# A change to a kernel

A Trainium2 kernel in Tile. Each change is traced through the code before it is run; then its result is given, and at the end why.

## The inputs

From the reference program:

~~~python
D_MODEL = 1024
BATCH = 1
SEQ = 1024
DEPTH = 1
CHUNK = 64
S5_WIDTH = 512
S5_GROUP = 16
S5_GROUPS = S5_WIDTH // S5_GROUP
S5_STATE = 64
CONV_WIDTH = 512
CONV_K = 3
ATTN_HEADS = 8
HEAD_DIM = 64
ATTN_WIDTH = ATTN_HEADS * HEAD_DIM
Q_BLOCK = 128
N_BRANCH = 3
MIX_WIDTH = S5_WIDTH + CONV_WIDTH + ATTN_WIDTH
D_FF = 4 * D_MODEL
IN_WIDTH = S5_WIDTH + 3 * CONV_WIDTH + 3 * ATTN_WIDTH + ATTN_HEADS + N_BRANCH * D_MODEL
EPS = 1e-6
NEG_INF = -1e30
kernel_name = "hybrid_s5_shortconv_fox_gated_encoder"
_drawn_inputs = setup_inputs
def setup_inputs(seed: int = 0) -> dict:
    key = jax.random.key(seed)
    ks = jax.random.split(key, 24)
    f32 = jnp.float32
    nrm = lambda k, shape, s: (jax.random.normal(k, shape, f32) * s)
    G, P, H = S5_GROUPS, S5_STATE, S5_GROUP
    x = jax.random.normal(ks[0], (BATCH, SEQ, D_MODEL), f32)
    g_pre_mix = 1.0 + nrm(ks[1], (DEPTH, D_MODEL), 0.05)
    w_in = nrm(ks[2], (DEPTH, D_MODEL, IN_WIDTH), D_MODEL ** -0.5)
    b_gate = nrm(ks[3], (DEPTH, N_BRANCH * D_MODEL), 0.01)
    n_idx = jnp.arange(P, dtype=f32)
    s5_a_re = -0.5 + nrm(ks[4], (DEPTH, G, P), 0.01)
    s5_a_im = math.pi * n_idx + nrm(ks[5], (DEPTH, G, P), 0.01)
    s5_log_dt = jax.random.uniform(ks[6], (DEPTH, G), f32, math.log(1e-3), math.log(1e-1))
    s5_b_re = nrm(ks[7], (DEPTH, G, P, H), (2.0 * H) ** -0.5)
    s5_b_im = nrm(ks[8], (DEPTH, G, P, H), (2.0 * H) ** -0.5)
    s5_c_re = nrm(ks[9], (DEPTH, G, H, P), (2.0 * P) ** -0.5)
    s5_c_im = nrm(ks[10], (DEPTH, G, H, P), (2.0 * P) ** -0.5)
    s5_d = nrm(ks[11], (DEPTH, G, H), 1.0)
    s5_w_glu = nrm(ks[12], (DEPTH, G, H, H), H ** -0.5)
    conv_w = nrm(ks[13], (DEPTH, CONV_K, CONV_WIDTH), CONV_K ** -0.5)
    fox_b_f = jnp.linspace(1.0, 6.0, ATTN_HEADS, dtype=f32)[None, :] + nrm(ks[14], (DEPTH, ATTN_HEADS), 0.1)
    w_branch = nrm(ks[15], (DEPTH, MIX_WIDTH, D_MODEL), S5_WIDTH ** -0.5)
    w_out = nrm(ks[16], (DEPTH, D_MODEL, D_MODEL), D_MODEL ** -0.5)
    g_post_mix = 1.0 + nrm(ks[17], (DEPTH, D_MODEL), 0.05)
    g_pre_mlp = 1.0 + nrm(ks[18], (DEPTH, D_MODEL), 0.05)
    w_ff1 = nrm(ks[19], (DEPTH, D_MODEL, D_FF), D_MODEL ** -0.5)
    w_ff2 = nrm(ks[20], (DEPTH, D_FF, D_MODEL), D_FF ** -0.5)
    g_post_mlp = 1.0 + nrm(ks[21], (DEPTH, D_MODEL), 0.05)
    return {"x": x, "g_pre_mix": g_pre_mix, "w_in": w_in, "b_gate": b_gate,
            "s5_a_re": s5_a_re, "s5_a_im": s5_a_im, "s5_log_dt": s5_log_dt,
            "s5_b_re": s5_b_re, "s5_b_im": s5_b_im, "s5_c_re": s5_c_re, "s5_c_im": s5_c_im,
            "s5_d": s5_d, "s5_w_glu": s5_w_glu, "conv_w": conv_w, "fox_b_f": fox_b_f,
            "w_branch": w_branch, "w_out": w_out, "g_post_mix": g_post_mix,
            "g_pre_mlp": g_pre_mlp, "w_ff1": w_ff1, "w_ff2": w_ff2, "g_post_mlp": g_post_mlp}
def setup_inputs(seed=0):
    import zlib
    import numpy as np
    out = dict(_drawn_inputs(seed))
    spreads = {}
    factors = {'b_gate': 8.0,
     's5_a_re': 64.0,
     's5_a_im': 29.84,
     's5_log_dt': 30.536,
     's5_b_re': 42.16,
     's5_b_im': 42.232,
     's5_c_re': 41.728,
     's5_c_im': 41.92}
    for name, (base, spread) in spreads.items():
        noise = np.random.default_rng([zlib.crc32(name.encode()), seed]).standard_normal(out[name].shape)
        drawn = base * np.exp(spread * noise) if base else spread * noise
        out[name] = __import__('jax').numpy.asarray(drawn.astype(out[name].dtype))
    for name, factor in factors.items():
        out[name] = (out[name] * factor).astype(out[name].dtype)
    return out
~~~

## The kernel

This version passes the check below. Parts that the changes do not touch are left out, as marked.

~~~python
import heapq
import math
from collections import deque
from contextlib import ExitStack, nullcontext
import concourse.bass as bass
import concourse.tile as tile
from concourse import mybir
from concourse.masks import make_identity
from concourse._compat import with_exitstack
F = mybir.dt.float32
R = mybir.dt.float32r
BF = mybir.dt.bfloat16
# ... lines 13 to 17 left out
P = 128
L = 1024
D = 1024
NT = L // P
KT = D // P
HALF = 512
# ... lines 24 to 32 left out
def hybrid_layer(ctx, tc, a, out, dbg=None):
    nc = tc.nc
    act, dve, pool, pe, sp = nc.scalar, nc.vector, nc.gpsimd, nc.tensor, nc.sync
    def pool_(name, bufs=1, **kw):
        if kw.get("space") != DRAM:
            kw["reuse_waits"] = "tile"
# ... lines 39 to 41 left out
    big = ctx.enter_context(pool_("big"))
    ws = ctx.enter_context(pool_("ws"))
    def ctile(shape, name, dt=F):
        return cst.tile(shape, dt, name=name, tag=name)
# ... lines 46 to 56 left out
    def split(hi, lo, src, scale=1.0, eng=None):
        act.activation(hi, src, AF.Copy, scale=scale)
# ... lines 59 to 73 left out
    clk = [0.0]
# ... lines 75 to 77 left out
    def spawn(gen, delay=0.0):
        heapq.heappush(events, (clk[0] + delay, seq[0], gen))
        seq[0] += 1
    def poll():
        while events and events[0][0] <= clk[0]:
            _, _, gen = heapq.heappop(events)
            d = next(gen, None)
            if d is not None:
                spawn(gen, d)
# ... lines 87 to 95 left out
    def mm(o, l, r, start, stop, cost):
        pe.matmul(o, l, r, start=start, stop=stop)
        clk[0] += cost
    def transp(o, i, idn):
        pe.transpose(o, i, idn)
        clk[0] += 0.107
    def dexp(o, x, pl, shape, nm):
        xc = pl.tile(shape, F, name=nm + "xc", tag=nm + "xc")
        nf = pl.tile(shape, F, name=nm + "nf", tag=nm + "nf")
        p = pl.tile(shape, F, name=nm + "p", tag=nm + "p")
        n2 = pl.tile(shape, I32, name=nm + "n2", tag=nm + "n2")
# ... lines 107 to 145 left out
    x1_s = [drm.tile([P, D], F, name=f"x1_s{j}", tag=f"x1_s{j}") for j in range(NT)]
    BP = ("P1", "P2", "P5", "P6", "P3", "P7", "P4")
    a_s = {m: [drm.tile([P, 4, HALF], F, name=f"a_{m}{j}", tag=f"a_{m}{j}") for j in range(4)]
           for m in ("P1", "P2", "P4")}
    ASUM = {"P5": 0, "P6": 1, "P7": 2, "P3": 3}
    as_s = [drm.tile([P, 4, 4, HALF], F, name=f"as_{j}", tag=f"as_{j}") for j in range(4)]
# ... lines 152 to 160 stand in the diff
    def wraw(src_ap, shape, name):
        raw = ws.tile([P] + shape, F, name=name, tag="raw", bufs=2)
        sp.dma_start(raw, src_ap)
        return raw
    def wsplit(raw, shape, name, eng=None):
        hi = ws.tile([P] + shape, R, name=name + "H", tag="wH", bufs=3)
        lo = ws.tile([P] + shape, R, name=name + "L", tag="wL", bufs=3)
        split(hi, lo, raw, eng=eng)
        return hi, lo
    def mm3(ps, wh, wl, xh, xl, start, stop):
        c = 0.000417 * xh.shape[-1]
        mm(ps, wh, xh, start, False, c)
        mm(ps, wh, xl, False, False, c)
        mm(ps, wl, xh, False, stop, c)
# ... lines 175 to 177 left out
    class Raw:
        def __init__(self, name, parts):
            self.name, self.parts, self.t = name, parts, None
        def get(self):
            if self.t is None:
                n = sum(w for _, w in self.parts)
                self.t = ws.tile([P, KT, n], F, name="r_" + self.name, tag="raw", bufs=2)
                o = 0
                for c0, w in self.parts:
                    sp.dma_start(self.t[:, :, o:o + w], w_in_k[:, :, c0:c0 + w])
                    o += w
            return self.t
    class Tile_:
        def __init__(self, raw, off, name, cons, ready=None):
            self.raw, self.off, self.name, self.cons, self.ready = raw, off, name, cons, ready
            self.w = None
        def split(self, eng=None):
            if self.w is None:
                r = self.raw.get()
# ... lines 197 to 201 left out
    def tiles(name, parts, n, cons, ready=None):
        raw = Raw(name, parts)
        return [Tile_(raw, i * P, f"{name}_{i}", cons(i), ready) for i in range(n)]
    def proj(tl, th):
        wh, wl = tl.split()
        ps = pp.tile([P, HALF], F, name=f"p_{tl.name}{th}", tag="pj", bufs=2)
        for kt in range(KT):
            mm3(ps, wh[:, kt, :], wl[:, kt, :], hts(0, th, kt), hts(1, th, kt), kt == 0, kt == KT - 1)
# ... lines 210 to 215 stand in the diff
            if nxt is None and not todo:
                yield DONE
                continue
            cur = nxt if nxt is not None else todo.popleft()
            cur.split()
            nxt = todo.popleft() if todo else None
            if nxt is not None:
                nxt.raw.get()
                if cur.name in ahead_of:
                    ahead_of[cur.name].get()
                elif todo:
                    todo[0].raw.get()
            while cur.ready is not None and not cur.ready():
                if not events:
# ... lines 230 to 239 stand in the diff
    xn_es = ExitStack()
    xp = xn_es.enter_context(pool_("xp"))
    xt = []
    def load_x(t):
        x_t = xp.tile([P, D], F, name=f"x{t}", tag="x", bufs=8)
        sp.dma_start(x_t, a["x"][t * P:(t + 1) * P, :])
        xt.append(x_t)
    def u_cons(j):
        def f(th, ps):
            if th == 0:
                uts[j] = up.tile([P, T, NC], F, name=f"ut{j}", tag="ut", bufs=3)
            act.activation(uts[j][:, :, th * 64:(th + 1) * 64], ps.rearrange("p (c s) -> p s c", s=T), AF.Copy)
# ... lines 252 to 263 left out
    ut_tiles[0].raw.get()
    ut_tiles[1].raw.get()
# ... lines 266 to 274 left out
    def x_square(t):
        jk = xp.tile([P, D], F, name=f"xj{t}", tag="xj", bufs=2)
        act.activation(jk, xt[t], AF.Square, accum_out=xsq[:, t:t + 1])
    def x_rs(t0, n, eng=None):
        sl = slice(t0, t0 + n)
        rsqrt1(xrs[:, sl], xsq[:, sl], xtm[:, sl], eng)
    def x_diag(t):
        dgs[t] = xp.tile([P, P], F, name=f"dg{t}", tag="dg", bufs=4)
        if t == 3:
            act.activation(dgs[t], ident, AF.Copy, scale=xrs[:, t:t + 1])
# ... lines 285 to 288 left out
        if (th, kt) not in pxs:
# ... lines 290 to 302 left out
        ps = x_bank(th, kt)
        hi, lo = hts(0, th, kt), hts(1, th, kt)
        act.activation(hi, ps, AF.Copy, scale=gcol[:, kt:kt + 1])
# ... lines 306 to 321 left out
        for kt in range(KT):
# ... lines 323 to 335 left out
        for kt in range(KT):
# ... lines 337 to 343 left out
        for th, js in ((0, (0, 1, 2)), (1, (0, 1, 2)), (0, (3,)), (1, (3,))):
# ... lines 345 to 356 left out
    while 0 not in uts or xn_es._exit_callbacks:
# ... lines 358 to 361 left out
    def st(name, shape=(P, G), dt=F, pl=None):
        return (pl or s5).tile(list(shape), dt, name=name, tag=name)
# ... lines 364 to 404 left out
    def s5_params():
# ... lines 406 to 458 left out
        cs = st("cs", pl=pr_)
# ... lines 460 to 566 left out
    SY = 1
    TRI = {}
    def s5_tables(j):
        gs = slice(8 * j, 8 * j + 8)
        def q4(name, tag, shape=(P, 8, P), **kw):
            return s5w.tile(list(shape), F, name=f"{name}{j}", tag=tag, **kw)
# ... lines 573 to 590 left out
    def s5_quarter(j):
        gs = slice(8 * j, 8 * j + 8)
        def q4(name, tag, shape=(P, 8, P), **kw):
            return s5w.tile(list(shape), F, name=f"{name}{j}", tag=tag, **kw)
# ... lines 595 to 608 left out
        yield SY * (3.9 if j else 15.0)
        tt(Bt, Bt, Bx, ADD)
        yield SY * 2.4
        Mi = q4("Mi", "D")
# ... lines 613 to 615 left out
        act.activation(Mi, pm, AF.Copy)
        CA = q4("CA", "E", (P, 8, T + 1, H))
        Cx = q4("Cx", "F", (P, 8, T + 1, H))
        for tau in range(T + 1):
            e1 = prr2[:, tau, gs].unsqueeze(2).to_broadcast([P, 8, H])
# ... lines 621 to 627 stand in the diff
        for g in range(8):
            mm(pk[0:H, g, :], Bb[:, 8 * j + g, :],
                      CA[:, g, 0:T, :].rearrange("p t h -> p (t h)"), True, True, 0.214)
        Kq = q4("Kq", "Z", (H, 8, P))
        act.activation(Kq, pk[0:H], AF.Copy)
# ... lines 633 to 642 left out
        yield SY * 1.3 if j else PX
        px = pp.tile([P, 8, P], F, name=f"px{j}", tag="s", bufs=2)
        for g in range(8):
            mm(px[:, g, :], Mi[:, g, :], U[:, g, :], True, True, 0.214)
# ... lines 647 to 652 left out
        yield SY * 2.6
# ... lines 654 to 657 left out
        Zs = q4("Zs", "D")
        act.activation(Zs[0:64], Z[64:128], AF.Copy)
        act.activation(Zs[64:128], Z[0:64], AF.Copy)
        yield SY * 2.6
        S = q4("S", "S")
        nv = P - 1
        dve.memset(S[:, :, 0:1], 0.0)
# ... lines 665 to 671 stand in the diff
                      S[:, g, :], True, False, 0.214)
            mm(py[:, g, :], Wi[:, g, :], U[:, g, :], False, True, 0.214)
        G1 = q4("G1", "Z")
        act.activation(G1, py, AF.Square)
# ... lines 676 to 679 left out
        for b in range(2):
            bs = slice(4 * b, 4 * b + 4)
            stt(gq[:, bs].rearrange("p g c -> p (g c)"), G1[:, bs].rearrange("p g c -> p (g c)"), 1.0,
                py[:, bs].rearrange("p g c -> p (g c)"), ADD, MUL)
        yield SY * (6.5 if j else 10.0)
        pz = pp.tile([P, 8, P], F, name=f"pz{j}", tag="s", bufs=2)
        for g in range(8):
            mm(pz[:, g, :], BD[:, g].rearrange("p t h -> p (t h)"), gq[:, g, :],
# ... lines 688 to 695 left out
        yield SY * 2.6
# ... lines 697 to 699 left out
    def conv_cons(which, j):
        def f(th, ps):
            sl = slice(th * HALF, (th + 1) * HALF)
            if which == "x":
                if th == 0:
                    cvt["xs"] = cv.tile([P, L], F, name=f"xs{j}", tag="xs", bufs=3)
                act.activation(cvt["xs"][:, sl], ps, AF.Copy)
            elif which == "c":
# ... lines 708 to 711 left out
                act.activation(vp[:, 2 + th * HALF:2 + (th + 1) * HALF], ps, AF.Copy)
# ... lines 713 to 718 left out
            else:
                if th == 0:
                    cvt["bs"] = cv.tile([P, L], F, name=f"bs{j}", tag="xs", bufs=3)
                act.activation(cvt["bs"][:, sl], ps, AF.Copy)
# ... lines 723 to 728 left out
        for which, c0 in (("x", C_X), ("c", C_C), ("b", C_B)):
# ... lines 730 to 757 left out
    for grp in (1, 0):
        n = 264 if grp else 256
        raw = wv_raw[grp].get()
        wh = vc.tile([P, KT, n], R, name=f"wvH{grp}", tag="wvH", bufs=2)
        wl = vc.tile([P, KT, n], R, name=f"wvL{grp}", tag="wvL", bufs=2)
        wv[grp] = (raw, wh, wl, n)
    zf = vc.tile([P, NT, 8], F, name="zf", tag="zf")
    def v_group(grp):
        raw, wh, wl, n = wv[grp]
        V = vt.tile([P, NT, 4, P], R, name=f"V{grp}", tag="V", bufs=2)
        Vt[grp] = V
        for t in range(NT):
            ps = pp.tile([P, HALF], F, name=f"pv{grp}{t}", tag="pj", bufs=2)
            c0 = (t % 4) * P
            for kt in range(KT):
                xh = hts(0, t // 4, kt)[:, c0:c0 + P]
                xl = hts(1, t // 4, kt)[:, c0:c0 + P]
# ... lines 775 to 880 left out
    def request_qk(hp):
        tl = tiles(f"q{hp}", [(C_Q + hp * P, P), (C_K + hp * P, P)], 2, qk_cons(hp),
                   ready=lambda: sdone.get(hp - 1, False))
        todo.extendleft(reversed(tl))
    def attention():
        units = [(hp, e, qb) for hp in range(4) for e in range(2) for qb in range(NT)]
        yc, PT, Pms = {}, {}, {}
        def scores(u):
            hp, e, qb = u
# ... lines 890 to 897 left out
            for c in range(nch):
                ks = slice(c * cw, c * cw + mw)
                last = c == nch - 1
                mm(ps[:, c, 0:mw], Q1[:, qs], K1[:, ks], True, False, 0.000417 * mw)
                mm(ps[:, c, 0:mw], Q2[0:68, qs], K2[0:68, ks], False, not last, 0.000417 * mw)
                if last:
                    mm(ps[:, c, cw - P:cw], identb, maskb, False, True, 0.06)
# ... lines 905 to 907 left out
            Pm = Pms[u] = at.tile([P, L], F, name=f"P{h}{qb}", tag="P", bufs=3)
# ... lines 909 to 913 left out
        def trans(u, k0):
            hp, e, qb = u
            h = 2 * hp + e
            jp = qb // 2
            if qb % 2 == 0 and k0 == 0:
                PT[u[:2], jp] = [at.tile([P, NT, 256], R, name=f"PT{hl}_{h}{jp}", tag=f"PT{hl}") for hl in range(2)]
            PTs = PT[u[:2], jp]
            qo = (qb % 2) * P
            kn = min(4, qb + 1 - k0)
            pt = pp.tile([P, 4, P], F, name=f"pt{h}{qb}{k0}", tag="tp", bufs=1)
            for k in range(kn):
                transp(pt[:, k, :], Pms[u][:, (k0 + k) * P:(k0 + k + 1) * P], ident)
            split(PTs[0][:, k0:k0 + kn, qo:qo + P], PTs[1][:, k0:k0 + kn, qo:qo + P], pt[:, 0:kn, :])
        def av_(u):
            hp, e, qb = u
            h = 2 * hp + e
            jp = qb // 2
            V = Vt[h // 4]
# ... lines 932 to 934 left out
            for kb in range(nk):
                lhs = V[:, kb, h % 4, :]
                q0 = P if kb == nk - 1 else 0
                mm(av[:, q0:], lhs, PTs[1][:, kb, q0:], kb == 0, False, 0.107)
                mm(av[:, q0:], lhs, PTs[0][:, kb, q0:], False, kb == nk - 1, 0.107)
            lo = at.tile([64, 256], F, name=f"lo{h}{jp}", tag="lo")
            act.activation(lo, av[64:128], AF.Copy)
            if e == 0 and jp == 0:
                yc[hp] = at.tile([P, L], F, name=f"yc{hp}", tag="yc", bufs=2)
            tt(yc[hp][64 * e:64 * e + 64, jp * 256:(jp + 1) * 256], av[0:64], lo, ADD)
            if e == 1 and jp == 3:
                act.dma_start(yc_s[hp], yc[hp])
        def tail(u):
            trans(u, 0)
            if u[2] >= 4:
                yield FILL_B
                trans(u, 4)
            if u[2] % 2 == 1:
# ... lines 953 to 958 stand in the diff
                if hp == 0:
                    request_qk(0)
# ... lines 961 to 974 stand in the diff
        yield 1.0
    FILL_A, FILL_B = 1.1, 0.6
    def w2_sums():
        w2_p = a["w_ff2"].rearrange("(i k p) e -> p i k e", p=P, k=2)
        yield 4.0
        for i in range(16):
# ... lines 981 to 990 left out
            for m, src in (("P5", b11), ("P6", t2), ("P7", b12), ("P4", b21)):
                sp.dma_start(t_s[m][i // 4][:, i % 4], src)
            yield 3.0
    with tc.manual_schedule(engines={mybir.EngineType.SP}):
        spawn(attention())
        spawn(w2_sums())
        run_with(ps_)
    es3.close()
    ext = ctx.enter_context(pool_("ext"))
    def ext8(name, shape):
        return ext.tile(shape, R, name=name, tag="e8", bufs=6)
    def y_load(th, b):
# ... lines 1003 to 1009 stand in the diff
            raw = ws.tile([P, 4, HALF], F, name=f"yr{th}{b}", tag="raw", bufs=2)
        for ct in range(4):
            if b == 0:
                sp.dma_start(raw[:, ct, :].rearrange("p (t c) -> p t c", t=T),
                             src[ct].rearrange("p (t c) -> p t c", t=T)[:, :, th * 64:(th + 1) * 64])
            else:
# ... lines 1016 to 1022 stand in the diff
                      yl[:, ct, :].rearrange("p (c t) -> p c t", t=T),
                      raw[:, ct, :].rearrange("p (t c) -> p c t", t=T))
        else:
            split(yh, yl, raw)
        return yh, yl
    def mps(name, shape=(P, HALF)):
        return mp.tile(list(shape), F, name=name, tag="m", bufs=8)
    def row(name, shape=(P, D)):
        return lt.tile(list(shape), F, name=name, tag="row", bufs=3)
    def small(name):
        return lt.tile([P, 1], F, name=name, tag="sm", bufs=6)
    def gvec(src, name):
        g = lt.tile([P, D], F, name=name, tag="g", bufs=2)
        sp.dma_start(g, src.partition_broadcast(P))
        return g
    accs = {}
    def rms_scale(src, jk, name):
        sq, rs, tm = small(name + "q"), small(name + "r"), small(name + "t")
        act.activation(jk, src, AF.Square, accum_out=sq)
# ... lines 1042 to 1059 stand in the diff
            seq_[i].split()
            for k in (1, 2):
                if i + k < len(seq_):
                    seq_[i + k].load()
            need = len(seq_[i].cuts)
            for k in (1, 2):
                if i + k < len(seq_):
                    need += len(seq_[i + k].cuts)
                    if k == 1 or need <= 3:
                        seq_[i + k].split()
            if i + 3 < len(seq_) and need <= 3:
                seq_[i + 3].load()
            for _ in seq_[i].run(seq_[i].w):
                poll()
            poll()
    FULL = slice(None)
    wb_k = a["w_branch"].rearrange("(b ct p) d -> b p ct d", b=3, p=P)
    wo_k = a["w_out"].rearrange("(kt p) e -> p kt e", p=P)
    w1_k = a["w_ff1"].rearrange("(kt p) f -> p kt f", p=P)
    w2_k = a["w_ff2"].rearrange("(ft p) e -> p ft e", p=P)
    yT, mT, h2 = {}, {}, {}
    macc, mac1 = {}, {}
    open_m = [0]
    def merged(hi, lo, m):
        open_m[0] += 1
        yield 2.0
        split(hi, lo, m, scale=0.5)
        open_m[0] -= 1
    def merge_item(th, dp, b):
# ... lines 1089 to 1098 stand in the diff
                    macc[d] = maccs[dp // 2][:, dp % 2 * 2 + d]
                else:
                    if b == 0:
                        mac1[dp, d] = mg.tile([P, HALF], F, name=f"ma{th}{dp}{d}", tag="ma", bufs=4)
                    macc[d] = mac1[dp, d]
            yh, yl = yT[th, b]
            for d in range(2):
                dt_ = 2 * dp + d
                if early:
                    if dp == 2:
                        ps = pp.tile([P, HALF], F, name=f"pb{th}{dt_}{b}", tag=("tp", "av")[d], bufs=1)
                    elif dp == 3:
                        ps = pp.tile([P, 2, HALF], F, name=f"pb{th}{dt_}{b}", tag="s", bufs=2)[:, 0]
                    else:
                        ps = pp.tile([P, HALF], F, name=f"pb{th}{dt_}{b}", tag="pj", bufs=2)
                    if dp < 2:
                        gt = gp.tile([P, HALF], F, name=f"gl{th}{dt_}{b}", tag="gt", bufs=2)
                    else:
                        gt = glate[0][:, dt_ - 4]
                else:
                    gt = mg.tile([P, HALF], F, name=f"gl{th}{dt_}{b}", tag="gl", bufs=4)
                    ps = mps(f"pb{th}{dt_}{b}")
                if not early or dp < 2:
                    sp.dma_start(gt, gt_s[b * 8 + dt_][:, sl])
                ds_ = slice(d * P, (d + 1) * P)
                for ct in range(4):
                    mm3(ps, wh[:, ct, ds_], wl[:, ct, ds_], yh[:, ct, :], yl[:, ct, :], ct == 0, ct == 3)
                if b == 0:
                    stt(macc[d], gt, 1.0, ps, ADD, MUL)
                else:
                    stt(ps, gt, 1.0, ps, ADD, MUL)
                    tt(macc[d], macc[d], ps, ADD)
# ... lines 1131 to 1169 stand in the diff
        yield 1.5
        hr = jk = None
        if not th:
            hr = jk = row(f"hr{t}")
        else:
            jk = r2.tile([P, D], F, name=f"jk{t}", tag="tm", bufs=2)
        rs = rms_scale(acc, jk, f"n1_{t}")
        yield 5.0
        with first():
            stt(acc, acc, rs, mixg[0], MUL, MUL)
            tt(acc, acc, xr_, ADD, dve if th else pool)
        yield 2.5 if th else 5.0
        if th:
            jk = r2.tile([P, D], F, name=f"jl{t}", tag="tm", bufs=2)
        with first():
            rs2 = rms_scale(acc, jk, f"n2_{t}")
        act.dma_start(x1_s[t], acc)
        yield 5.0
        if th:
            hr = r2.tile([P, D], F, name=f"hr{t}", tag="hr", bufs=2)
        with first():
            stt(hr, acc, rs2, mixg[1], MUL, MUL)
# ... lines 1192 to 1199 stand in the diff
            for k in range(4):
                kt = kh * 4 + k
                transp(pt[:, k, :], hr[:, kt * P:(kt + 1) * P], ident)
# ... lines 1203 to 1208 stand in the diff
            act.activation(tk["B11"][:, :, cs], pts[0], AF.Copy)
            tt(tk["D"][:, :, cs], pts[1], tk["B11"][:, :, cs], SUB)
        else:
# ... lines 1212 to 1218 stand in the diff
            act.activation(tb[:, 0], b12, AF.Copy)
            act.activation(tk["B22", 0][:, :, cs], b22, AF.Copy)
            tt(tb[:, 1], b12, tk["B11"][:, :, cs], SUB)
            tt(tm[:, 0], b22, tb[:, 1], SUB)
            tt(tb[:, 0], b22, tb[:, 0], SUB)
            tt(tm[:, 1], tk["D"][:, :, cs], tb[:, 0], SUB)
            tt(tk["B22", 1][:, :, cs], b22, tk["B22", 0].bitcast(F)[:, :, cs], SUB)
# ... lines 1226 to 1241 stand in the diff
        if where is None:
            return [wsplit(raw[:, 2 * i:2 * i + 2, :], [2, HALF], f"wo{kc}{e}_{i}") for i in range(2)]
        h, l = [where(f"wo{n}{kc}{e}", [P, 4, HALF]) for n in "HL"]
        for i in range(2):
# ... lines 1246 to 1273 stand in the diff
    def w1_load(i):
        if i not in raws:
            raws[i] = ws.tile([P, KT, 256], F, name=f"w1r{i}", tag="raw", bufs=2)
            sp.dma_start(raws[i], w1_k[:, :, i * 256:(i + 1) * 256])
        return raws[i]
    def prod(name, w, c, xh, xl):
        ps = mps(name)
        wh, wl = w
        for k in range(4):
            mm3(ps, wh[:, c + k, :], wl[:, c + k, :], xh[:, k, :], xl[:, k, :], k == 0, k == 3)
# ... lines 1284 to 1286 left out
    def defer(k, fn):
        due.append((stage[0] + k, fn))
    def run_due():
        while due and due[0][0] <= stage[0]:
            due.pop(0)[1]()
    def put_a(i, m, c):
        act.activation(c, c, AF.Relu)
        act.activation(c, c, AF.Square)
        if m is not None:
            act.dma_start(a_s[m][i // 4][:, i % 4], c)
    def cov_load(i):
        if i % 2 == 0:
            n = min(2, KC - i)
            raws["c"] = ws.tile([P, n, KT, P], F, name=f"w1h{i}", tag="raw", bufs=2)
# ... lines 1301 to 1303 left out
    class Pair:
        def __init__(self, i):
            self.i = i
        def prep_a(self):
            i = self.i
            if i < KC:
                raw = cov_load(i)
            else:
                raw = w1_load(i)[:, :, 0:P]
            with tc.high_priority():
                self.wa = wsplit(raw, [KT, P], f"wa{i}")
        def prep_b1(self):
# ... lines 1316 to 1319 left out
            s_ = self.s = r2.tile([P, 2, 4, P], F, name=f"s12_{i}", tag="hr", bufs=2)
# ... lines 1321 to 1323 left out
        def prep_b2(self):
            i = self.i
            raw = w1_load(i)
            s_ = r2.tile([P, 2, 4, P], F, name=f"s34_{i}", tag="tm", bufs=2)
# ... lines 1328 to 1344 left out
            o = lt.tile([P, 2, HALF], F, name=f"o11_{i}", tag="row", bufs=3)
# ... lines 1346 to 1359 left out
            o = lt.tile([P, HALF], F, name=f"o11_{i}", tag="row", bufs=3)
# ... lines 1361 to 1365 left out
            self.u = lt.tile([P, 2, HALF], F, name=f"u_{i}", tag="row", bufs=3)
# ... lines 1367 to 1377 left out
        def run_b2(self):
            i = self.i
            p7 = prod(f"P7_{i}", self.wb2, 0, tk["T3", 0], tk["T3", 1])
# ... lines 1381 to 1384 left out
            p3 = prod(f"P3_{i}", self.wb2, 4, tk["B22", 0], tk["B22", 1])
# ... lines 1386 to 1395 left out
        def run_b3(self):
            i = self.i
            p4 = prod(f"P4_{i}", self.wb3, 0, tk["T4", 0], tk["T4", 1])
# ... lines 1399 to 1402 left out
    def ff1_early(p, nxt):
        p[0].run_p1()
        nxt[0]()
# ... lines 1406 to 1409 left out
        nxt[1]()
# ... lines 1411 to 1413 left out
    def ff1_stages(ps_):
        A = lambda p: [(p.prep_a, p.run_a)]
# ... lines 1416 to 1426 left out
    w2_q = a["w_ff2"].rearrange("(i k p) e -> k p i e", p=P, k=2)
    WHOLE = {"P1": (0, 0), "P2": (1, 0), "P3": (1, 1)}
    NX = 8
    XS_ = [(m, c) for m in BP for c in range(NX)]
    xs_t = {}
    sl_t, pst = {}, {}
    def x_load(n):
        m, c = XS_[n]
        pl, kw = ((big, dict(tag="t8", bufs=8)) if n // 4 % 3 != 1 else (ext, dict(tag="e8", bufs=6)))
        t = xs_t[n] = pl.tile([P, 2, 2, HALF], F, name=f"x{n}", **kw)
        k0 = 2 * (c % 2)
        if m in ASUM:
            sp.dma_start(t[:, :, 0], as_s[c // 2][:, k0:k0 + 2, ASUM[m]])
        else:
            sp.dma_start(t[:, :, 0], a_s[m][c // 2][:, k0:k0 + 2])
        if m in WHOLE:
            k, e = WHOLE[m]
            sp.dma_start(t[:, :, 1], w2_q[k][:, 2 * c:2 * c + 2, e * HALF:(e + 1) * HALF])
        else:
            sp.dma_start(t[:, :, 1], t_s[m][c // 2][:, k0:k0 + 2])
    SL = [(m, k) for m in BP for k in range(16)]
    NS = 8
    def slice_prep(n):
# ... lines 1450 to 1452 left out
        if r < 3:
            h = ws.tile([P, 2, HALF], R, name=f"sh{n}", tag="wH", bufs=3)
            l = ws.tile([P, 2, HALF], R, name=f"sl{n}", tag="wL", bufs=3)
        else:
            if r < 5:
                t = ws.tile([P, 2, 2, HALF], R, name=f"st{n}", tag="raw", bufs=2)
            else:
                t = fa.tile([P, 2, 2, HALF], R, name=f"st{n}", tag="st", bufs=3)
            h, l = t[:, 0], t[:, 1]
        split(h, l, xs_t[n // 2][:, n % 2])
        sl_t[n] = (h, l)
    XL = 8
    TAIL = 8
    LA = 4
    def slice_run(n):
        m, k = SL[n]
        last = m == "P4" and k >= 16 - TAIL
        if k == 0:
            for t in range(4):
                pst[t] = mps(f"{m}f{t}")
        if last and k < 15:
            return
        for t in range(4):
            for kk in (range(16 - TAIL, 16) if last else (k,)):
                h, l = sl_t[n - k + kk]
                x = slice(t * P, (t + 1) * P)
                mm(pst[t], h[:, 0, x], h[:, 1], kk == 0, False, 0.214)
                mm(pst[t], h[:, 0, x], l[:, 1], False, False, 0.214)
                mm(pst[t], l[:, 0, x], h[:, 1], False, kk == 15, 0.214)
            if k == 15:
                evac(m, t, pst[t])
        if last and m == "P4":
# ... lines 1485 to 1487 left out
    def evac(m, t, ps):
# ... lines 1489 to 1491 left out
        if m == "P1":
            act.activation(x[1], ps, AF.Copy)
        elif m == "P2":
            tt(x[0], ps, x[1], ADD)
            fin_sq(t, 0, x[0])
        elif m == "P5":
            act.activation(x[2], ps, AF.Copy)
        elif m == "P6":
# ... lines 1500 to 1502 left out
        elif m == "P3":
# ... lines 1504 to 1506 left out
        elif m == "P7":
# ... lines 1508 to 1511 left out
        elif m == "P4":
            tt(x[1], ps, x[1], ADD)
            fin_sq(t + 4, 0, x[1])
    def load_x1(t):
        if t % 2 == 0:
            fx["x", t // 2] = ext.tile([P, 2, D], F, name=f"fx{t}", tag="e8", bufs=6)
            for j in range(2):
                sp.dma_start(fx["x", t // 2][:, j], x1_s[t + j])
    def fin_sq(t, e, src):
        if "g" not in fx:
            fx["g"] = fa.tile([P, D], F, name="gfin", tag="gfin")
            fx["s"] = fa.tile([P, NT, 2], F, name="fq", tag="fq")
            sp.dma_start(fx["g"], a["g_post_mlp"].partition_broadcast(P))
        jk = fa.tile([P, HALF], F, name=f"fjk{t}{e}", tag="fjk", bufs=2)
        act.activation(jk, src, AF.Square, accum_out=fx["s"][:, t, e:e + 1])
        tt(src, src, fx["g"][:, e * HALF:(e + 1) * HALF], MUL, pool)
    FG = ((0, 1), (2, 3), (4,), (5,), (6,), (7,))
    cs_ = {}
    def final(t, c0, c1):
        cs_[t] = c0, c1
# ... lines 1532 to 1535 left out
        s1, rs, tm = (fa.tile([P, n], F, name=f"f{k}{t}", tag=f"fs{t}{k}") for k in range(3))
        sq = fx["s"][:, grp[0]:t + 1]
        tt(s1, sq[:, :, 0], sq[:, :, 1], ADD)
        rsqrt1(rs, s1, tm)
        for i, t in enumerate(grp):
            r = rs[:, i:i + 1]
            for e, c in enumerate(cs_[t]):
                es = slice(e * HALF, (e + 1) * HALF)
                xr_ = fx["x", t // 2][:, t % 2, es]
                if e and t < NT - 1:
                    act.activation(c, c, AF.Copy, scale=r)
                    tt(c, c, xr_, ADD, pool)
                else:
                    stt(c, c, r, xr_, MUL, ADD)
                sp.dma_start(out[t * P:(t + 1) * P, es], c)
    def new_acc(ts_, pl):
# ... lines 1552 to 1560 stand in the diff
    while True:
        more = next(ps_) is not DONE
        if raw is None and not todo:
            raw = y_load(0, 0)
            left = 32
# ... lines 1566 to 1575 stand in the diff
    run_items(mga[:1], mga[1:])
    glate.append(ext.tile([P, 4, HALF], F, name="glate", tag="e8", bufs=6))
# ... lines 1578 to 1587 stand in the diff
    lt_es = ExitStack()
    lt = lt_es.enter_context(pool_("lt"))
# ... lines 1590 to 1606 stand in the diff
    run_items(mg1[10:11], mg1[11:])
    W[1, 0] = wo_block(1, 0, None)
    run_items(mg1[11:])
    W[1, 1] = wo_block(1, 1, ext8)
    while open_m[0]:
# ... lines 1612 to 1623 stand in the diff
        nxt = [p.prep_a for p in pairs[i + 2:i + 4]] if i + 2 < KC else [s_[0] for s_ in stages[:AH]]
        for _ in ff1_early(pairs[i:i + 2], nxt):
            poll()
    settle()
    for n, (_, run) in enumerate(stages):
# ... lines 1629 to 1636 left out
        elif to_end == 1:
            for k in range(2):
                slice_prep(k)
        for _ in run():
            poll()
        poll()
    while due:
# ... lines 1644 to 1653 left out
    for n in range(len(SL)):
        while ahead < min(len(SL), n + LA + 1):
# ... lines 1656 to 1668 left out
def kernel(**inputs):
# ... lines 1670 to 1674 left out
    for name in _INS:
        v = np.ascontiguousarray(np.asarray(inputs[name])[0])
        arrays[f"in_{name}"] = v
        aps[name] = nc.dram_tensor(f"in_{name}", v.shape, mybir.dt.from_np(v.dtype), kind="ExternalInput").ap()
    out = nc.dram_tensor("out_0", (L, D), F, kind="ExternalOutput").ap()
# ... lines 1680 to 1683 left out
~~~

## The check

Each version is built for the chip and then run in the instruction-level simulator with its race detector on. The run must end, and the outputs must be finite and agree with the reference within bounds. A version can fail by a data race, a semaphore race, a deadlock, NaN or inf, wrong values, a read of memory that it has not written, or a refusal by the build. The simulator fills memory that was never written with NaN and refuses most reads of bytes that still belong to an earlier tile. Tile gives a tile its slot at its first write; tiles of one tag take their slots in the order in which the code first writes them, while other ready work may be reordered; a deadlock over slots is found when the kernel is built.

## Change 1, to the kernel above

~~~diff
--- before.py
+++ after.py
@@ -152,9 +152,9 @@
     t_s = {m: [drm.tile([P, 4, HALF], F, name=f"t_{m}{j}", tag=f"t_{m}{j}") for j in range(4)]
            for m in ("P5", "P6", "P7", "P4")}
     cum_s = drm.tile([4, 8, L], F, name="cum_s", tag="cum_s")
-    def big8(name, shape):
-        return big.tile(shape, R, name=name, tag="t8", bufs=8)
-    hT = {(hl, th, kh): big8(f"hT{hl}{th}{kh}", [P, 4, HALF])
+    def big8(name, shape, ring, dt=R):
+        return big.tile(shape, dt, name=name, tag=f"t{ring}", bufs=4)
+    hT = {(hl, th, kh): big8(f"hT{hl}{th}{kh}", [P, 4, HALF], th)
           for th in range(2) for kh in range(2) for hl in range(2)}
     def hts(hl, th, kt):
         return hT[hl, th, kt // 4][:, kt % 4, :]
@@ -210,6 +210,7 @@
             if kt == KT - 1:
                 tl.cons(th, ps)
             yield
+    ahead_us = [0.0]
     def proj_stream():
         nxt = None
         while True:
@@ -230,10 +231,12 @@
                     raise RuntimeError("stuck")
                 clk[0] = max(clk[0], events[0][0])
                 poll()
+            late = nxt is not None and nxt.ready is not None and nxt.raw is not cur.raw
             for th in range(2):
                 for kt, _ in enumerate(proj(cur, th)):
-                    if nxt is not None and (th, kt) == (0, 5):
+                    if nxt is not None and (th, kt) == ((1, 0) if late else (0, 5)):
                         nxt.split()
+                    ahead_us[0] = 0.64 * (15 - 8 * th - kt + 16 * (nxt is not None))
                     yield
     up_es = ExitStack()
     up = up_es.enter_context(pool_("up", side="right"))
@@ -621,7 +624,7 @@
             e2 = pii2[:, tau, gs].unsqueeze(2).to_broadcast([P, 8, H])
             tt(CA[:, :, tau, :], C1t[:, gs, :], e1, MUL)
             tt(Cx[:, :, tau, :], C2t[:, gs, :], e2, MUL, pool)
-        yield SY * (3.9 if j else 13.0)
+        yield SY * (13.0, 3.9, 3.9, 1.5)[j]
         tt(CA, CA, Cx, ADD)
         yield SY * 2.4
         pk = pp.tile([P, 8, P], F, name=f"pk{j}", tag="s", bufs=2)
@@ -665,7 +668,7 @@
         tt(S[:, :, 1:P], Z[:, :, 0:nv], TR[:, :, 0:nv], MUL)
         tt(Zs[:, :, 0:nv], Zs[:, :, 0:nv], TI[:, :, 0:nv], MUL)
         tt(S[:, :, 1:P], S[:, :, 1:P], Zs[:, :, 0:nv], SUB)
-        yield SY * 15.0
+        yield SY * (11.0 if j == 3 else 15.0)
         py = pp.tile([P, 8, P], F, name=f"py{j}", tag="s", bufs=2)
         for g in range(8):
             mm(py[:, g, :], CA[:, g, 1:T + 1, :].rearrange("p t h -> p (t h)"),
@@ -953,6 +956,7 @@
                 yield FILL_B
                 av_(u)
         prev = None
+        dur, asked, t0 = {}, {}, 0.0
         for n, u in enumerate(units):
             hp = u[0]
             if n % 16 == 0:
@@ -961,14 +965,20 @@
                 while not sdone.get(("qk", hp)):
                     yield 1.3
                 yield 4.0
+                t0 = clk[0]
             scores(u)
             if n % 16 == 15:
                 sdone[hp] = True
             yield FILL_A
             if prev is not None:
                 yield from tail(prev)
-            if n % 16 == 12 and hp < 3:
+            k = n % 16
+            if k < 8:
+                dur[k] = clk[0] - t0
+            elif hp < 3 and not asked.get(hp) and (k == 15 or ahead_us[0] >= sum(dur[q] for q in range(k - 7, 7))):
+                asked[hp] = True
                 request_qk(hp + 1)
+            t0 = clk[0]
             prev = u
         yield 3.0
         yield from tail(prev)
@@ -1003,7 +1013,7 @@
         sl = slice(th * HALF, (th + 1) * HALF)
         src = (ya_s, yb_s, yc_s)[b]
         if th:
-            raw = big.tile([P, 4, HALF], F, name=f"yr{th}{b}", tag="t8", bufs=8)
+            raw = big8(f"yr{th}{b}", [P, 4, HALF], 0, F)
         elif b == 2:
             raw = ext.tile([P, 4, HALF], F, name=f"yr{th}{b}", tag="e8", bufs=6)
         else:
@@ -1016,7 +1026,8 @@
                 sp.dma_start(raw[:, ct, :], src[ct][:, sl])
         return raw
     def y_split(th, b, raw, y=None, cts=range(4)):
-        yh, yl = y or [(ext8 if th or b else big8)(f"y{n}{th}{b}", [P, 4, HALF]) for n in "HL"]
+        yh, yl = y or [ext8(f"y{n}{th}{b}", [P, 4, HALF]) if th or b else big8(f"y{n}{th}{b}", [P, 4, HALF], 0)
+                         for n in "HL"]
         if b == 0:
             for ct in cts:
                 split(yh[:, ct, :].rearrange("p (c t) -> p c t", t=T),
@@ -1042,18 +1053,27 @@
         rsqrt1(rs, sq, tm, pool)
         return rs
     class Item:
-        def __init__(self, name, src, shape, cuts, run):
-            self.name, self.src, self.shape, self.cuts, self.run = name, src, shape, cuts, run
-            self.raw = self.w = None
+        def __init__(self, name, shape, cuts, run):
+            self.name, self.shape, self.cuts, self.run = name, shape, cuts, run
+            self.raw = self.w = self.two = None
         def load(self):
             if self.raw is None:
-                self.raw = ws.tile([P] + self.shape, F, name="r_" + self.name, tag="raw", bufs=2)
-                sp.dma_start(self.raw, self.src)
+                self.raw = self.two.half(self)
         def split(self):
             self.load()
             if self.w is None:
                 with tc.high_priority():
                     self.w = [wsplit(self.raw[ix], shp, f"{self.name}_{i}") for i, (ix, shp) in enumerate(self.cuts)]
+    class Two:
+        def __init__(self, i0, i1, src):
+            self.of, self.src, self.t = (i0, i1), src, None
+            i0.two = i1.two = self
+        def half(self, item):
+            if self.t is None:
+                self.t = ws.tile([P, 4, HALF], F, name="r_" + self.of[0].name, tag="raw", bufs=2)
+                sp.dma_start(self.t, self.src)
+            k = self.of.index(item)
+            return self.t[:, :, 256 * k:256 * k + 256]
     def run_items(items, tail=()):
         seq_ = list(items) + list(tail)
         for i in range(len(items)):
@@ -1089,10 +1109,10 @@
         def run(w):
             wh, wl = w[0]
             sl = slice(th * HALF, (th + 1) * HALF)
-            if dp == 0 and b == (0 if th else 1):
+            if dp == 0 and b == 2:
                 for kh in range(2):
                     for hl in range(2):
-                        mT[hl, th, kh] = big8(f"m{hl}{th}{kh}", [P, 4, HALF])
+                        mT[hl, th, kh] = big8(f"m{hl}{th}{kh}", [P, 4, HALF], 1 - th)
             early = th == 0 and b == 0
             for d in range(2):
                 if th == 0:
@@ -1131,39 +1151,16 @@
                 if b == 2:
                     spawn(merged(mT[0, th, dt_ // 4][:, dt_ % 4, :], mT[1, th, dt_ // 4][:, dt_ % 4, :], macc[d]))
                 yield
-        return Item(f"wb{th}{dp}{b}", wb_k[b][:, :, dp * 256:(dp + 1) * 256], [4, 256],
-                    [((FULL,), [4, 256])], run)
+        return Item(f"wb{th}{dp}{b}", [4, 256], [((FULL,), [4, 256])], run)
     glate = []
-    wps = {}
-    def rows_item(name, src_k, k0, e, toks, lhs, after=None):
-        def run(w):
-            for t in toks:
-                if k0 == 0:
-                    wps[t, e] = mps(f"{name}p{t}")
-                ps = wps[t, e]
-                for k in range(4):
-                    wh, wl = w[k // 2]
-                    xh, xl = lhs(t, k)
-                    mm(ps, xh, wh[:, k % 2, :], k0 + k == 0, False, 0.214)
-                    mm(ps, xh, wl[:, k % 2, :], False, False, 0.214)
-                    mm(ps, xl, wh[:, k % 2, :], False, k0 + k == 7, 0.214)
-                if k0:
-                    act.activation(accs[t][:, e * HALF:(e + 1) * HALF], ps, AF.Copy)
-                if after is not None:
-                    after(t)
-                yield
-        return Item(name, src_k[:, k0:k0 + 4, e * HALF:(e + 1) * HALF], [4, HALF],
-                    [((FULL, slice(2 * i, 2 * i + 2), FULL), [2, HALF]) for i in range(2)], run)
     mixg = []
     def mix(t):
         th = t // 4
         first = tc.high_priority if th else nullcontext
+        while t in (2, 3) and t - 2 not in turned:
+            yield 1.0
         if not mixg:
             mixg.extend([gvec(a["g_post_mix"], "gpost"), gvec(a["g_pre_mlp"], "gmlp")])
-        if t == 0:
-            for kh in range(2):
-                for hl in range(2):
-                    h2[hl, kh] = big8(f"h2{hl}{kh}", [P, 4, HALF])
         acc = accs[t]
         xr_ = row(f"xr{t}")
         sp.dma_start(xr_, a["x"][t * P:(t + 1) * P, :])
@@ -1192,8 +1189,12 @@
         c0 = (t % 4) * P
         cs = slice(c0, c0 + P)
         yield 5.0
-        while th and not (wo_done and clk[0] >= wo_done[0] + 8.0 * (t - 4)):
+        while not (len(wo_done) > th and clk[0] >= wo_done[th] + (8.0 if th else 6.0) * (t % 4)):
             yield 1.0
+        if t == 0:
+            for kh in range(2):
+                for hl in range(2):
+                    h2[hl, kh] = big8(f"h2{hl}{kh}", [P, 4, HALF], 1)
         pts = []
         for kh in range(2):
             pt = mps(f"pth{t}{kh}", (P, 4, P))
@@ -1203,6 +1204,7 @@
             pts.append(pt)
             if not th:
                 split(h2[0, kh][:, :, cs], h2[1, kh][:, :, cs], pt)
+        turned.add(t)
         if not th:
             if t == 0:
                 tk["B11"], tk["D"] = [lt.tile([P, 4, HALF], F, name=n, tag="sa", bufs=2) for n in ("b11f", "bdf")]
@@ -1212,7 +1214,7 @@
             for n in ("T2", "T1", "B22", "T3", "T4"):
                 if (n, 0) not in tk:
                     for hl in range(2):
-                        tk[n, hl] = (ext8 if n in EXTK else big8)(f"{n}{hl}", [P, 4, HALF])
+                        tk[n, hl] = ext8(f"{n}{hl}", [P, 4, HALF]) if n in EXTK else big8(f"{n}{hl}", [P, 4, HALF], 0)
             b12, b22 = pts
             tm = r2.tile([P, 2, 4, P], F, name=f"tm{t}", tag="tm", bufs=2)
             tb = lt.tile([P, 2, 4, P], F, name=f"tb{t}", tag="row", bufs=3)
@@ -1226,16 +1228,9 @@
             for n, src in (("T2", tm[:, 0]), ("T1", tb[:, 1]), ("T3", tb[:, 0]), ("T4", tm[:, 1])):
                 act.activation(tk[n, 0][:, :, cs], src, AF.Copy)
                 tt(tk[n, 1][:, :, cs], src, tk[n, 0].bitcast(F)[:, :, cs], SUB)
-    tk = {}
+    tk, turned = {}, set()
     EXTK = ("B22", "T1", "T2")
     KC = 8
-    def wo_item(th, kc, e):
-        def lhs(t, k):
-            c0 = (t % 4) * P
-            return mT[0, th, kc][:, k, c0:c0 + P], mT[1, th, kc][:, k, c0:c0 + P]
-        last = kc == 1 and e == 1
-        return rows_item(f"wo{th}{kc}{e}", wo_k, 4 * kc, e, range(4 * th, 4 * th + 4), lhs,
-                         (lambda t: spawn(mix(t), 17.0 * (t % 4))) if last else None)
     def wo_block(kc, e, where):
         raw = ws.tile([P, 4, HALF], F, name=f"woR{kc}{e}", tag="raw", bufs=2)
         sp.dma_start(raw, wo_k[:, 4 * kc:4 * kc + 4, e * HALF:(e + 1) * HALF])
@@ -1246,28 +1241,32 @@
             sl = slice(2 * i, 2 * i + 2)
             split(h[:, sl, :], l[:, sl, :], raw[:, sl, :])
         return [(h[:, 2 * i:2 * i + 2, :], l[:, 2 * i:2 * i + 2, :]) for i in range(2)]
-    def wo_second(W):
-        for t in range(4, 8):
+    def wo_all(W):
+        order = [(t, e, kc) for kc in range(2) for t in range(2) for e in range(2)]
+        order += [(t, e, kc) for t in range(2, 8) for e in range(2) for kc in range(2)]
+        ps = {}
+        for t, e, kc in order:
+            th = t // 4
             cs = slice((t % 4) * P, (t % 4 + 1) * P)
-            ps = {}
-            for e, kc in (((0, 0), (1, 0), (0, 1), (1, 1)) if t == 4 else
-                          ((0, 0), (0, 1), (1, 0), (1, 1)) if t < 7 else ((1, 0), (1, 1), (0, 0), (0, 1))):
-                if kc == 0:
-                    ps[e] = mps(f"wl{t}{e}")
-                for k in range(4):
-                    wh, wl = [w[:, k % 2, :] for w in W[kc, e][k // 2]]
-                    xh, xl = mT[0, 1, kc][:, k, cs], mT[1, 1, kc][:, k, cs]
-                    mm(ps[e], xh, wh, kc == 0 and k == 0, False, 0.214)
-                    mm(ps[e], xh, wl, False, False, 0.214)
-                    mm(ps[e], xl, wh, False, kc == 1 and k == 3, 0.214)
-                if kc:
-                    act.activation(accs[t][:, e * HALF:(e + 1) * HALF], ps[e], AF.Copy)
-                    if (t, e) == (5, 0):
-                        pairs[0].prep_a()
-                    if e == (t < 7):
-                        spawn(mix(t))
-                poll()
-        wo_done.append(clk[0])
+            if kc == 0:
+                ps[t, e] = mps(f"wl{t}{e}")
+            for k in range(4):
+                wh, wl = [w[:, k % 2, :] for w in W[kc, e][k // 2]]
+                xh, xl = mT[0, th, kc][:, k, cs], mT[1, th, kc][:, k, cs]
+                mm(ps[t, e], xh, wh, kc == 0 and k == 0, False, 0.214)
+                mm(ps[t, e], xh, wl, False, False, 0.214)
+                mm(ps[t, e], xl, wh, False, kc == 1 and k == 3, 0.214)
+            if kc:
+                if t not in accs:
+                    new_acc([t], lt)
+                act.activation(accs[t][:, e * HALF:(e + 1) * HALF], ps[t, e], AF.Copy)
+                if (t, e) == (5, 0):
+                    pairs[0].prep_a()
+                if e:
+                    spawn(mix(t))
+                    if t % 4 == 3:
+                        wo_done.append(clk[0])
+            poll()
     wo_done = []
     NF = 16
     raws, s1t, us = {}, {}, {}
@@ -1552,9 +1551,12 @@
         for t in ts_:
             accs[t] = pl.tile([P, D], F, name=f"acc{t}", tag=f"acc{t % 4}")
     mga = [merge_item(0, dp, 0) for dp in range(4)]
-    mg0 = [merge_item(0, dp, b) for dp in range(4) for b in (1, 2)]
+    mg0 = [merge_item(0, dp, b) for b in (1, 2) for dp in range(4)]
     mg1 = [merge_item(1, dp, b) for d2 in (0, 2) for b in range(3) for dp in (d2, d2 + 1)]
-    wo0 = [wo_item(0, kc, e) for kc in range(2) for e in range(2)]
+    for k in range(12):
+        its = (mga + mg0 + mg1)[2 * k:2 * k + 2]
+        b, h = (k // 2, k % 2) if k < 6 else (k % 3, k // 3 - 2)
+        Two(*its, wb_k[b][:, :, h * HALF:(h + 1) * HALF])
     todo.extend(reserve)
     left = 16 * len(todo) + 64
     raw = None
@@ -1566,10 +1568,10 @@
         left -= 1
         if left == 14:
             mga[0].split()
-        if left in (11, 9, 7, 5):
-            yT[0, 0] = y_split(0, 0, raw, yT.get((0, 0)), [(11, 9, 7, 5).index(left)])
+        if left in (8, 6, 4, 2):
+            yT[0, 0] = y_split(0, 0, raw, yT.get((0, 0)), [(8, 6, 4, 2).index(left)])
         if left == 2:
-            maccs = [big.tile([P, 4, HALF], F, name=f"macc{k}", tag="t8", bufs=8) for k in range(2)]
+            maccs = [big8(f"macc{k}", [P, 4, HALF], 0, F) for k in range(2)]
         if not more:
             break
     assert (0, 0) in yT
@@ -1578,10 +1580,10 @@
     for k in range(4):
         sp.dma_start(glate[0][:, k], gt_s[4 + k][:, 0:HALF])
     run_items(mga[1:2], mga[2:])
+    raw2 = y_load(0, 2)
     raw1 = y_load(0, 1)
     run_items(mga[2:3], mga[3:])
     yT[0, 1] = y_split(0, 1, raw1)
-    raw2 = y_load(0, 2)
     run_items(mga[3:], mg0)
     es1.close()
     mp = ctx.enter_context(pool_("mp", space=PSUM))
@@ -1590,17 +1592,20 @@
     mg_es = ExitStack()
     mg = mg_es.enter_context(pool_("mg"))
     mg0[1].split()
+    yraw = [y_load(1, b) for b in range(2)]
+    run_items(mg0[:1], mg0[1:])
     yT[0, 2] = y_split(0, 2, raw2)
-    run_items(mg0[:4], mg0[4:])
-    yraw = [y_load(1, b) for b in range(3)]
-    run_items(mg0[4:], wo0)
-    new_acc(range(4), lt)
-    for b in range(3):
-        run_items(wo0[b:b + 1], wo0[b + 1:] + mg1)
-        yT[1, b] = y_split(1, b, yraw[b])
-    run_items(wo0[3:], mg1)
+    run_items(mg0[1:3], mg0[3:])
+    for ct in range(4):
+        yT[1, 0] = y_split(1, 0, yraw[0], yT.get((1, 0)), [ct])
+        run_items(mg0[3 + ct:4 + ct], mg0[4 + ct:] + mg1)
+    yraw.append(y_load(1, 2))
+    run_items(mg0[7:], mg1)
+    yT[1, 1] = y_split(1, 1, yraw[1])
+    run_items(mg1[:2], mg1[2:])
+    yT[1, 2] = y_split(1, 2, yraw[2])
     W = {}
-    run_items(mg1[:8], mg1[8:])
+    run_items(mg1[2:8], mg1[8:])
     W[0, 0] = wo_block(0, 0, ext8)
     run_items(mg1[8:10], mg1[10:])
     W[0, 1] = wo_block(0, 1, ext8)
@@ -1612,12 +1617,11 @@
         clk[0] = max(clk[0], events[0][0])
         poll()
     mg_es.close()
-    new_acc(range(4, 8), lt)
     r2_es = ExitStack()
     r2 = r2_es.enter_context(pool_("r2"))
     pairs = [Pair(i) for i in range(NF)]
     stages = ff1_stages(pairs)
-    wo_second(W)
+    wo_all(W)
     AH = 2
     pairs[1].prep_a()
     for i in range(0, KC, 2):
~~~

### Trace

1. The hunks in order.
- Hunk 1: `big8` gains `ring` and `dt`. Its tag becomes `t{ring}` with `bufs=4`, and hT goes to ring `th`.
- proj_stream: `late` moves one split, and `ahead_us` is a Python float.
- s5_quarter: two yield times change.
- attention: `request_qk` is triggered from `dur` and `ahead_us`.
- y_load and y_split: yr1b and y00 move to ring 0.
- Item/Two: one [P,4,512] "raw" tile serves two merge items.
- merge_item: mT is created at b == 2, on ring `1 - th`.
- rows_item, wps and wo_item go away. mix gains `turned` and per-half `wo_done`; h2 goes to ring 1, T3 and T4 to ring 0.
- wo_all replaces wo_second: "m" PSUM tiles, and acc tiles through `new_acc([t], lt)`.
- Main sequence: mg0 order, Two pairs, y loads, maccs on ring 0, wo calls.

2. Ring 0, in order of first write: hT for th=0 (4), yH00, yL00, macc0, macc1, yr10, yr11, yr12, mT for th=1 (4), T3 and T4 (hi and lo, 4). Could a fifth tile wait on something that needs it? yr10 and yr11 need y00, which the four mga items have read before `yraw = [y_load(1, b) for b in range(2)]`'s successors need the data. yr12 needs one of the held slots, for example that of macc0, whose last reader is `merged` for dp 1, b 2, at mg0[5]; yr12 comes after mg0[6]. That split is on ScalarE and VectorE and does not depend on the SP load. T3 and T4 wait for `len(wo_done) > 1`, after the last mT read. The ring order closes.

3. Ring 1: hT for th=1 (4), mT for th=0 (4), h2 (4). h2 is made after `wo_done[0]`, appended at t = 3, e = 1, after the last `mT[.., 0, ..]` matmul. This also closes.

4. Two: with `its = (mga + mg0 + mg1)[2k:2k+2]`, k=0 is mga dp 0,1 with b=0, h=0; k=4 is mg0 b=2, dp 0,1, giving (2,0); k=9 is mg1 d2=2, b=0, giving b=0, h=1. The half is `[:, :, 256*k:256*k+256]`, shape [P,4,256], equal to the old `dp*256` columns. Every item gets a `two` before its first load. Values match.

5. wo_all: the first eight entries hold four PSUM groups open (t 0,1; e 0,1), each its own tile in "m" with 8 bufs. From t=2 on each group is kc 0 then kc 1. `start` is `kc == 0 and k == 0`, `stop` is on `kc == 1 and k == 3`. The TensorE rule on first_mm per bank holds, because each [P,512] fp32 tile is a whole bank. The previous code's `after` spawns are replaced by `if e: spawn(mix(t))`, and accs exist by then.

6. acc tags: acc6 shares `acc2` with acc2. Could its ScalarE copy block mix(2), which itself waits on `turned` 0? mix(0) needs only `wo_done[0]`, set at t = 3, so the Python waits end. mix(2)'s instructions read an already written acc2 and can be placed ahead of the copy. No cycle is shown by the printed lines.

7. ext8: glate, yr02, y01 (2), y02 (2) fill six. yT10 takes the slots of glate and yr02; yr02 is split just before. yT11 follows the b=1 items of mg0, yT12 the b=2 items. W00 comes after mg1[:8], where b=0 is finished for both d2. Closed.

8. Tag names in `big`: does anything still use the old tag? `big8` now writes t0 and t1, yr1b and maccs go through `big8`. The printed `x_load`, which no hunk alters, keeps `(big, dict(tag="t8", bufs=8)) if n // 4 % 3 != 1`. For n = 0 the condition is 0 != 1, so x0 is allocated in `big` under "t8", shape [P,2,2,HALF], 8 KiB per partition. Before the change that tag was the same eight slots as hT and the rest. Now it is a third tag.

9. Size of `big`, since slots are shared only inside a tag: t0 is 4 × 8192 = 32768 B, t1 the same, t8 is 8 × 8192 = 65536 B. The total is 131072 B, against 65536 B before. `big` is entered on `ctx` and is never closed, so it spans everything.

10. Does the extra 65536 B fit? Pools alive together during FF1, from printed tags only:
- ws: raw 2 × 8192, wH 3 × 4096, wL 3 × 4096 = 40960.
- ext: e8 6 × 8192 = 49152.
- lt: row 3 × 4096, g 2 × 4096, sa 2 × 8192, acc 4 × 4096 = 53248.
- r2: tm and hr, 2 × 4096 each = 16384.

These are 159744 B. With the old `big` that is 225280 B, 220 KiB. This is above the 208 KiB the Trainium skill gives after the DMA-descriptor scratch, but under the 224 KiB active per partition, so this passing kernel evidently gives up less scratch. With the new `big` it is 290816 B, 284 KiB, past even the 224 KiB of physical memory on the Trainium skill's SBUF page.

11. Could lt and r2 be left out of the sum? At the slice stage alone, new big 131072 + ws 40960 + ext 49152 = 221184 B. fa adds st 3 × 8192, gfin 4096 and fjk 2 × 2048 = 32768, giving 253952 B, 248 KiB, again above 224 KiB. The result does not depend on the lines left out, whose pools only add.

12. Remaining hunks: the `late` split still runs before `cur = nxt` uses it, and `cur.split()` repeats it harmlessly. `dur[0..7]` is filled before k = 8 reads `range(k-7, 7)`, and k == 15 forces the request. These close.

13. Weighing: ring order, Two and wo_all close on printed lines. The leftover "t8" tag in x_load doubles `big` by 64 KiB on every schedule, and pool placement comes before anything runs. The forecast is that the build stops for lack of SBUF space.

Verdict before the run: the build refuses it (chance of passing: 8 in 100).

### Result

The version was refused by the build.

~~~text
ValueError: Not enough space for pool "xp" with 42.625 kb per partition, max_allocated=0 in MemoryType.SB. There was 41.0625 kb per partition left
  Pool allocated at kernel.py:244
  line 1685, in kernel: hybrid_layer(tc, aps, out)
~~~

## Trying a fix

Steps 8 to 10 found this: the leftover "t8" in `x_load` adds 64 KiB to `big`. Pool "xp", asking 42.625 kb with 41.0625 left, is 1.5625 kb short. The x tiles must share the slots of "t0" and "t1".

~~~diff
--- before.py
+++ after.py
@@ -1432,5 +1432,6 @@
     def x_load(n):
         m, c = XS_[n]
-        pl, kw = ((big, dict(tag="t8", bufs=8)) if n // 4 % 3 != 1 else (ext, dict(tag="e8", bufs=6)))
+        pl, kw = ((big, dict(tag=f"t{int(n // 4 % 3 == 0)}", bufs=4)) if n // 4 % 3 != 1
+                  else (ext, dict(tag="e8", bufs=6)))
         t = xs_t[n] = pl.tile([P, 2, 2, HALF], F, name=f"x{n}", **kw)
         k0 = 2 * (c % 2)
~~~

`big` returns to 2 × 4 × 8 KiB = 64 KiB, so "xp" has about 105 kb. x0 to x3 follow h2 in ring 1, x8 to x11 follow T3 and T4 in ring 0, and x12 reuses x0's slot, twelve tiles later as before. The risks are a load placed before the last h2 read in left-out lines, and a second fault in the reordered mix or merge work. Both look smaller than the fault removed. Chance of passing: 84 in 100.

The patched version deadlocked.

~~~text
DeadlockException: Deadlock detected!
Tile wa1H_9046 (needed by I-9048, InstActivation from kernel.py::58) is waiting for a slot of tag 'wH' of pool 'ws' (bufs=3); all of that tag's slots are held by wa0H_8727, wo10_0H_8221, wo10_1H_8225.
Tile w1h4_9199 (needed by I-9200, InstDMACopy from kernel.py::1301) is waiting for a slot of tag 'raw' of pool 'ws' (bufs=2); all of that tag's slots are held by w1h0_8724, w1h2_9065.
Tile x0_11277 (needed by I-11279, InstDMACopy from kernel.py::1444) is waiting for a slot of tag 't1' of pool 'big' (bufs=4); all of that tag's slots are held by h200_8559, h201_8561, h210_8560, h211_8562.
Tile hr3_8684 (needed by I-8688, InstActivation from kernel.py::1052) is waiting for a slot of tag 'row' of pool 'lt' (bufs=3); all of that tag's slots are held by hr2_8610, xr3_8665, xr4_8669.
[cut]
~~~

### A second try, on top of the first

The space fault is gone; a slot cycle that it hid now shows. In "row", hr2, xr3 and xr4 hold all three slots and hr3 waits. xr3 ends at mix(3)'s add, which needs the statistic that hr3's Square writes. Tag "sm" fixes first-write order, so xr4's add waits behind that Square, and likely so does hr2's scaling. The change's `turned` gate delays mix(3), while `wo_all` spawns mix(4) at once, so xr4 slips between xr3 and hr3. The waits for wa1H, w1h4 and x0 likely follow, since `wo_all` cannot finish. The second half must start its rows only after hr3's first write. Then hr3 gets xr2's slot and xr4 waits for xr3. Gating there keeps the three slots and mix(3)'s own gate.

~~~diff
--- before.py
+++ after.py
@@ -1158,5 +1158,5 @@
         th = t // 4
         first = tc.high_priority if th else nullcontext
-        while t in (2, 3) and t - 2 not in turned:
+        while t in (2, 3) and t - 2 not in turned or th and 3 not in begun:
             yield 1.0
         if not mixg:
@@ -1172,4 +1172,5 @@
             jk = r2.tile([P, D], F, name=f"jk{t}", tag="tm", bufs=2)
         rs = rms_scale(acc, jk, f"n1_{t}")
+        begun.add(t)
         yield 5.0
         with first():
@@ -1229,5 +1230,5 @@
                 act.activation(tk[n, 0][:, :, cs], src, AF.Copy)
                 tt(tk[n, 1][:, :, cs], src, tk[n, 0].bitcast(F)[:, :, cs], SUB)
-    tk, turned = {}, set()
+    tk, turned, begun = {}, set(), set()
     EXTK = ("B22", "T1", "T2")
     KC = 8
~~~

The order becomes xr2, hr2, xr3, hr3, xr4. hr3 waits at most for xr2, whose add uses earlier statistics, and xr4 for xr3, whose add no longer depends on it. By the `clk` counts mix(4) starts only a few units later, well before its transposes. No space is added. The risk is a further cycle in the cut message, over "sm", "m" or "raw", that this one hid. Chance of passing: 66 in 100.

The patched version passed the check.

The run shows that the version passes the check with the x tiles in the slots of "t0" and "t1" and with a later start of the second half's rows. The patched version was not run on a chip. Both patches cure their faults. The gate gives up mix(4)'s earlier start. "must start its rows only after hr3's first write" is too strong: the th = 1 branch keeps its scratch under "tm", and hr3 outside "row" would also break this cycle.

## Why change 1 failed

Without `offset=`, Tile shares slots only inside one tag of a pool, and an open pool reserves every tag's slots at once. Before the change every tile of `big` used one tag, so the x tiles added nothing.

The second fault follows from another rule of Tile: tiles of one tag are first written in code order. A tile that arrives early can therefore hold the slot that an earlier chain needs, while its own release waits behind that chain. Before the change `spawn(mix(t), 17.0 * (t % 4))` started the first half's mixes without the `turned` gate, and merge items stood between them and `wo_second`, whose matmuls for t = 4 come before mix(4).

On a chip. The build refuses this version, so no program exists and nothing reaches a chip.

The trace in hindsight. The forecast was right. Steps 8 and 9 decided it, and they hold. Step 10's term "raw 2 × 8192" is low: the weights split into [P, KT, 264] tiles need a raw tile of 8448 B, so ws and the totals of steps 10 and 11 are 512 B short. Step 10 also leaves out the printed `sm` tag of lt. Neither slip changes the forecast. Its "evidently gives up less scratch" is an inference from the kernel's passing. Steps 10 and 11 looked at FF1 and the slice stage, while the build stopped earlier, at xp.

Step 6 showed that the Python waits of mix end, but step 13's statement that `wo_all` closes on printed lines is false. Neither step followed the three slots of "row" while mix(2), mix(3) and mix(4) overlap. The deadlock after the first try lay there, so the change held a second fault that the trace missed. The patched version passes with both cured.

To carry over. When a change renames or splits a pool tag, search every allocation in that pool for the old name: a leftover user reserves its own slots beside the new ones for as long as the pool is open. When a change delays one of several overlapping generators, recount the slots of each tag that they share, in the new order of first writes.
